# A change to a kernel

A Trainium2 kernel in Tile for eight cores. Each change is traced through the code before it is run; then its result is given, and at the end why.

## The inputs

From the reference program:

~~~python
D_MODEL = 1024
BATCH = 1
SEQ = 1024
DEPTH = 1
GRID_W = 64
CTX_LEN = 256
N_HEADS_NA = 8
HEAD_DIM_NA = 64
WIN_H = 8
WIN_W = 16
NA_QCOLS = 16
NA_KCOLS = 32
N_HEADS_MLA = 8
MLA_Q_RANK = 768
MLA_KV_RANK = 256
MLA_NOPE_DIM = 64
MLA_ROPE_DIM = 32
MLA_V_DIM = 64
D_FF = 2816
ROPE_BASE = 10000.0
RMS_EPS = 1e-6
ATTN_QBLOCK = 128
N_MOD = 9
HALF_STEP = 0.5
NA_WIDTH = N_HEADS_NA * HEAD_DIM_NA
MLA_QK_DIM = MLA_NOPE_DIM + MLA_ROPE_DIM
IN_SPLITS = (NA_WIDTH, 2 * NA_WIDTH, 3 * NA_WIDTH, 3 * NA_WIDTH + MLA_Q_RANK,
             3 * NA_WIDTH + MLA_Q_RANK + MLA_KV_RANK,
             3 * NA_WIDTH + MLA_Q_RANK + MLA_KV_RANK + MLA_ROPE_DIM)
IN_COLS = IN_SPLITS[-1] + 2 * D_MODEL
kernel_name = 'hybrid_natten_mla_macaron_block'
_drawn_inputs = setup_float32
def setup_float32(seed: int = 0) -> dict:
    key = jax.random.key(0)
    ks = jax.random.split(key, 24)
    nrm = lambda k, shape, s: jax.random.normal(k, shape, jnp.float32) * s
    D = D_MODEL
    return {
        'x': nrm(ks[0], (BATCH, SEQ, D), 1.0),
        'c': nrm(ks[1], (BATCH, D), 1.0),
        'ctx': nrm(ks[2], (BATCH, CTX_LEN, D), 1.0),
        'c_ctx': nrm(ks[3], (D,), 1.0),
        'w_ada': nrm(ks[4], (DEPTH, D, N_MOD * D), 0.5 * D ** -0.5),
        'b_ada': nrm(ks[5], (DEPTH, N_MOD * D), 0.02),
        'norm_g': 1.0 + nrm(ks[6], (DEPTH, 6, D), 0.02),
        'ffn1_w1': nrm(ks[7], (DEPTH, D, D_FF), D ** -0.5),
        'ffn1_w3': nrm(ks[8], (DEPTH, D, D_FF), D ** -0.5),
        'ffn1_w2': nrm(ks[9], (DEPTH, D_FF, D), D_FF ** -0.5),
        'w_in': nrm(ks[10], (DEPTH, D, IN_COLS), D ** -0.5),
        'b_gate': nrm(ks[11], (DEPTH, 2 * D), 0.1),
        'g_q_lora': 1.0 + nrm(ks[12], (DEPTH, MLA_Q_RANK), 0.02),
        'g_kv_lora': 1.0 + nrm(ks[13], (DEPTH, MLA_KV_RANK), 0.02),
        'w_uq': nrm(ks[14], (DEPTH, MLA_Q_RANK, N_HEADS_MLA * MLA_QK_DIM), MLA_Q_RANK ** -0.5),
        'w_ukv': nrm(ks[15], (DEPTH, MLA_KV_RANK, N_HEADS_MLA * (MLA_NOPE_DIM + MLA_V_DIM)), MLA_KV_RANK ** -0.5),
        'rpb': nrm(ks[16], (DEPTH, N_HEADS_NA, 2 * WIN_H - 1, 2 * WIN_W - 1), 0.1),
        'w_o_na': nrm(ks[17], (DEPTH, NA_WIDTH, D), NA_WIDTH ** -0.5),
        'w_o_mla': nrm(ks[18], (DEPTH, N_HEADS_MLA * MLA_V_DIM, D), (N_HEADS_MLA * MLA_V_DIM) ** -0.5),
        'w_out': nrm(ks[19], (DEPTH, D, D), D ** -0.5),
        'ffn2_w1': nrm(ks[20], (DEPTH, D, D_FF), D ** -0.5),
        'ffn2_w3': nrm(ks[21], (DEPTH, D, D_FF), D ** -0.5),
        'ffn2_w2': nrm(ks[22], (DEPTH, D_FF, D), D_FF ** -0.5),
    }
def setup_float32(seed=0):
    import zlib
    import numpy as np
    out = dict(_drawn_inputs(seed))
    spreads = {}
    factors = {'norm_g': 5.431, 'b_gate': 5.141, 'g_q_lora': 8.0, 'g_kv_lora': 8.0, 'rpb': 8.0}
    for name, (base, spread) in spreads.items():
        noise = np.random.default_rng([zlib.crc32(name.encode()), seed]).standard_normal(out[name].shape)
        drawn = base * np.exp(spread * noise) if base else spread * noise
        out[name] = jnp.asarray(drawn.astype(out[name].dtype))
    for name, factor in factors.items():
        out[name] = (out[name] * factor).astype(out[name].dtype)
    return out
def setup_inputs():
    return {k: jnp.asarray(v).astype(jnp.bfloat16) for k, v in setup_float32(0).items()}
~~~

## The kernel

This version passes the check below. Parts that the changes do not touch are left out, as marked.

~~~python
import numpy as np
import ml_dtypes
import concourse.bass as bass
from concourse import mybir
from concourse.libnrt import PhysicalAddress, get_dma_mask_from_physical, logical_to_physical_core_id
BF = mybir.dt.bfloat16
F32 = mybir.dt.float32
HF = mybir.dt.float16
AF = mybir.ActivationFunctionType
OP = mybir.AluOpType
AX = mybir.AxisListType
ALL = [list(range(8))]
AXES = ("core_a", "core_b", "hbm")
NEG = -30000.0
EPS = 1e-6
def input_shard_spec():
    return {
        "x": (None, ("core_a", "core_b"), None),
        "ctx": (None, ("core_a", "core_b"), None),
        "ffn1_w1": (None, None, "hbm"),
        "ffn1_w3": (None, None, "hbm"),
        "ffn1_w2": (None, "hbm", None),
        "ffn2_w1": (None, None, "hbm"),
        "ffn2_w3": (None, None, "hbm"),
        "ffn2_w2": (None, "hbm", None),
        "rpb": (None, AXES, None, None),
    }
# ... lines 28 to 42 left out
def _rope_tables():
    half = 8
    freqs = 10000.0 ** (-np.arange(half, dtype=np.float32) / half)
    t = np.arange(1024)
    r = (t // 64).astype(np.float32)[None, :] * freqs[:, None].astype(np.float32)
    c = (t % 64).astype(np.float32)[None, :] * freqs[:, None].astype(np.float32)
    cos = np.concatenate([np.cos(r), np.cos(r), np.cos(c), np.cos(c)], 0)
    sin = np.concatenate([-np.sin(r), np.sin(r), -np.sin(c), np.sin(c)], 0)
    return np.concatenate([cos, sin], 0).astype(np.float32)
# ... lines 52 to 67 left out
def kernel(tc, ins, outs):
    nc = tc.nc
    V, A, T, P, S = nc.vector, nc.scalar, nc.tensor, nc.gpsimd, nc.sync
# ... lines 71 to 77 left out
    def pool(name, bufs=1, **kw):
        p = tc.tile_pool(name=name, bufs=bufs, **kw)
        return p
    with pool("per") as per, pool("wt") as wt, tc.psum_pool(name="ps", bufs=1) as ps, \
            tc.tile_pool(name="dr", bufs=1, space=bass.MemoryType.DRAM) as dr:
        def mm(shape, dt=F32):
            return ps.tile(shape, dt, name="mm", tag="mm", bufs=4)
        def big(shape, dt=F32):
            return ps.tile(shape, dt, name="big", tag="big", bufs=2)
        ident = per.tile([128, 128], BF, name="ident")
        identh = per.tile([128, 128], HF, name="identh")
        onesb = per.tile([128, 128], BF, name="onesb")
        mhalf = per.tile([128, 1], F32, name="mhalf")
        onesh = per.tile([128, 128], HF, name="onesh")
        vraw = per.tile([79, 128], BF, name="vraw")
        vraw0 = per.tile([18, 128], BF, name="vraw0")
        vec = per.tile([128, 97], F32, name="vec")
        mine1 = per.tile([128, 2, 2], F32, name="mine1")
        mine2 = per.tile([128, 7, 2], F32, name="mine2")
        every1 = per.tile([128, 8, 4], F32, name="every1")
        every2 = per.tile([128, 8, 14], F32, name="every2")
        ms = per.tile([128, 4], F32, name="ms")
        tabo = per.tile([128, 128], HF, name="tabo")
        am = per.tile([128, 3, 2, 8], F32, name="am")
        gm = per.tile([128, 4, 8], HF, name="gm")
        gbc = per.tile([128, 4, 1024], HF, name="gbc")
        hgb = per.tile([128, 16], F32, name="hgb")
        xo = per.tile([128, 1024], BF, name="xo", tag="xo")
        xco = per.tile([32, 1024], BF, name="xco", tag="xco")
        x1 = per.tile([128, 1024], F32, name="x1")
        yr = per.tile([128, 1024], HF, name="yr", tag="yr")
        yrc = per.tile([32, 1024], HF, name="yrc", tag="yrc")
        nar = per.tile([128, 8, 320], HF, name="nar")
        mlr = per.tile([128, 8, 288], HF, name="mlr")
        h2 = per.tile([128, 8, 160], HF, name="h2")
        SYNC = mybir.DependencyInfo(mybir.DependencyClass.Sync, mybir.DependencyReason.DATA)
        NOSYNC = mybir.DependencyInfo(mybir.DependencyClass.NoSync, mybir.DependencyReason.DATA)
        chain, held, pows = [], [], []
        def hold(inst):
            held[:] = [[inst, 3]]
        def ld(out, in_, deep=3):
            d = S.dma_start(out=out, in_=in_)
            if held:
                tc.add_manual_dep(d.ins, held[0][0].ins.name, SYNC, reason="an exchange goes first")
                held[0][1] -= 1
                if not held[0][1]:
                    held.pop()
            if len(chain) >= deep:
                tc.add_manual_dep(d.ins, chain[-deep].ins.name, SYNC, reason="bulk load pacing")
            chain.append(d)
            return d
        p1 = tc.tile_pool(name="p1", bufs=1)
        p1p = p1.__enter__()
        xp = p1p.tile([128, 1024], BF, name="xp")
        xcp = p1p.tile([64, 1024], BF, name="xcp")
# ... lines 133 to 135 left out
        wada1 = wt.tile([128, 8, 256], BF, name="wada1", tag="wukv")
        A.dma_start(out=vraw0[0:8], in_=i["c"][0].rearrange("(k p) -> k p", p=128))
        S.dma_start(out=vraw0[16:18], in_=brows[bass.ds(pid * 2, 2)])
        S.dma_start(out=wada1[:], in_=i["w_ada"][0, :, bass.ds(pid * 256, 256)].rearrange("(k p) n -> p k n", p=128))
        A.dma_start(out=vraw0[8:16], in_=i["c_ctx"].rearrange("(k p) -> k p", p=128))
        A.dma_start(out=ident[:], in_=ident_d[:])
        S.dma_start(out=xo[:], in_=xd[bass.ds(hb * 128, 128), :])
        S.dma_start(out=xp[:], in_=xd[bass.ds(128 - hb * 128, 128), :])
        S.dma_start(out=xcp[0:32], in_=cd[bass.ds(hb * 32, 32), :])
        S.dma_start(out=xcp[32:64], in_=cd[bass.ds(32 - hb * 32, 32), :])
# ... lines 146 to 151 left out
        S.dma_start(out=tabo[64:128], in_=rope_d[:, bass.ds(pid * 128, 128)])
        S.dma_start(out=vraw[0:7], in_=brows[bass.ds(pid * 7 + 16, 7)])
# ... lines 154 to 157 left out
        def fill(ap, value):
            tc.add_manual_dep(P.memset(ap, value).ins, pows[-1].ins.name, NOSYNC, reason="the norm's path goes first")
        def sumsq(pool_, src, T_, ss, scale=1.0):
            tag = "sq_jc" if T_ == 32 else "sq_j"
            j = pool_.tile([128, 512 if T_ == 32 else 1024], BF, name="sq_j", tag=tag, bufs=1)
            A.activation(out=j[:T_, 0:src.shape[-1]], in_=src, func=AF.Square, scale=scale, accum_out=ss)
        def power(pool_, e, T_):
            r = pool_.tile([128, 1], F32, name="rs_r", tag="rs_r", bufs=4)
            pows.append(P.tensor_tensor(out=r[:T_], in0=e, in1=mhalf[:T_, 0:1], op=OP.pow))
            return r, pows[-1]
        def rstd(pool_, parts, scale, eps, T_):
            t = pool_.tile([128, 2], F32, name="rs_t", tag="rs_t", bufs=4)
            r = pool_.tile([128, 1], F32, name="rs_r", tag="rs_r", bufs=4)
            V.tensor_scalar(out=t[:T_, 0:1], in0=parts[0], scalar1=scale, scalar2=eps, op0=OP.mult, op1=OP.add)
            n = 0
            for p in parts[1:]:
                V.scalar_tensor_tensor(out=t[:T_, 1:2], in0=p, scalar=scale, in1=t[:T_, 0:1], op0=OP.mult, op1=OP.add)
                n = 1
            pows.append(P.tensor_tensor(out=r[:T_], in0=t[:T_, n:n + 1], in1=mhalf[:T_, 0:1], op=OP.pow))
            return r
        def transposed(xn, T_):
            pts = []
            for q in range(2):
                pt = mm([128, 4, 128], HF)
                for k in range(4):
                    T.transpose(pt[:, k, :T_], xn[:T_, (q * 4 + k) * 128:(q * 4 + k + 1) * 128], identh[:T_, :T_])
                pts.append(pt)
            return pts
        mall1 = every1[:].rearrange("p r (b v) -> p (r b) v", v=2)
        mall2 = every2[:].rearrange("p r (b v) -> p (r b) v", v=2)
        def mj(j, v):
            return mall1[:, j * 8:(j + 1) * 8, v] if j < 2 else mall2[:, j * 8 - 16:j * 8 - 8, v]
        def gn(j):
            return vec[:, 25 + j * 8:25 + (j + 1) * 8]
        def modulate(dst, src, which, v, on_act):
            for k in range(8):
                a = am[:, which, v, k:k + 1]
                sh = mj(which * 3, v)[:, k:k + 1]
                if on_act(k):
                    A.activation(out=dst(k), in_=src(k), func=AF.Identity, scale=a, bias=sh)
                else:
                    V.tensor_scalar(out=dst(k), in0=src(k), scalar1=a, scalar2=sh, op0=OP.mult, op1=OP.add)
        def p2p(cc, sem, dst, src, ns=2000):
            for arm in tc.SwitchCoreId([mybir.EngineType.Pool], n=128):
                pa = PhysicalAddress.from_phys(arm.pa.phys ^ 1)
                mask = get_dma_mask_from_physical(arm.pa.phys, pa.phys)
                cc.remote_dma(dst, src, pid=pa.pnc, routing_id=pa.rid, dma_engine_mask=mask, remote_sem=sem)
            cc.wait_inc(sem, 16, acquire=[dst], expected_ns=ns)
        def alltoall(cc, sem, dst, src):
            for arm in tc.SwitchCoreId([mybir.EngineType.Pool], n=256):
                me, peers = _peers(arm)
                cc.remote_dma_fused([
                    bass.RemoteDMATransfer(dma_engine_mask=m, src=src(r), dst=bass.Dst(dst(me), rid=pa.rid, pnc=pa.pnc, write_sem=sem.sem))
                    for r, pa, m in peers])
            cc.wait_inc(sem, 16, acquire=[dst(None)], expected_ns=3000)
        FCH = [(0, 2), (2, 3), (5, 3), (8, 3)]
        def load_ffn(w1, w3, nm):
            up = []
            for n, (f0, nf) in enumerate(FCH):
                t = wt.tile([128, 2, 8, nf * 128], BF, name=f"{nm}u{n}", tag=f"wu{n}")
                for m, w in enumerate((w1, w3)):
                    for q in range(2):
                        ld(t[:, m, q * 4:q * 4 + 4], w[0, q * 512:(q + 1) * 512, f0 * 128:(f0 + nf) * 128].rearrange("(k p) n -> p k n", p=128))
                up.append(t)
            return up
        def load_w2(w2, nm):
            t = wt.tile([128, 11, 1024], BF, name=f"{nm}d", tag="wdown")
            for f0 in range(0, 11, 2):
                nf = min(2, 11 - f0)
                ld(t[:, f0:f0 + nf], w2[0, f0 * 128:(f0 + nf) * 128].rearrange("(f p) n -> p f n", p=128))
            return t
        def ffn_up(pool_, up, h, n, act, between=lambda f: None):
            for n_, (f0, nf) in enumerate(FCH):
                for fl in range(nf):
# ... lines 232 to 237 left out
                    th = pool_.tile([128, 320], F32, name="f_th", tag="f_th", bufs=2)
                    w = pool_.tile([128, 320], F32, name="f_w", tag="f_w", bufs=2)
# ... lines 240 to 243 left out
        H = [slice(0, 512), slice(512, 1024)]
        def warm(src, n):
            w = mm([128, 512])
            for _ in range(n):
                T.matmul(w[:], identh[:], src, start=True, stop=True)
        def ffn_down(act, m, dn, pt, add=None, mid=None):
            py = [pt([128, 512]) for _ in range(2)]
            def added(half):
                return T.matmul(py[half][:m], identh[:m, :m], add[:, H[half]], start=False, stop=True)
            for half, hs in enumerate(H):
                for f in range(11):
                    mi = T.matmul(py[half][:m], act(f), dn[:, f, hs], start=f == 0, stop=f == 10 and add is None)
                    if add is not None and half and f >= 3:
                        if f == 3:
                            first = added(0)
                        else:
                            tc.add_manual_dep(mi.ins, first.ins.name, NOSYNC, reason="the first half is wanted first")
# ... lines 261 to 265 left out
        def send_part(cc, pool_, py, m0, m1, sem, dst, ns=2000):
            ys = pool_.tile([128, 1024], HF, name="ys", tag=f"ys{m0}", bufs=1)
            V.tensor_copy(ys[0:m1, H[0]], py[0][0:m1])
            last = A.copy(out=ys[0:m1, H[1]], in_=py[1][0:m1])
            p2p(cc, sem, dst, ys[m0:m1], ns)
            return ys, last
        def finish(pool_, py, T_, g, eps, xres, xout, which=None, v=0, dst=None, done=lambda q: None, ms0=None, ms1=None):
            x = "c" if T_ == 32 else ""
            st = pool_.tile([128, 10], F32, name="fst", tag="fst" + x, bufs=1)
            t = pool_.tile([128, 1024], F32, name="po_t", tag="po_t" + x, bufs=1)
            def c(k):
                return st[:T_, k:k + 1]
            for q, hs in enumerate(H):
                sumsq(pool_, py[q][:T_], T_, c(q), 1.0 / 32)
                V.tensor_tensor(out=t[:T_, hs], in0=py[q][:T_], in1=gbc[:T_, g, hs], op=OP.mult)
                if which is not None:
                    tj = pool_.tile([128, 512], BF, name="tj", tag="tj" + x, bufs=1)
# ... lines 283 to 298 left out
            for q, hs in enumerate(H):
                ix = V.scalar_tensor_tensor(out=xout[:, hs], in0=t[:T_, hs], scalar=r[:T_], in1=xres[:, hs], op0=OP.mult, op1=OP.add)
                if which is not None:
                    tc.add_manual_dep(ix.ins, im.ins.name, NOSYNC, reason="the norm's path goes first")
# ... lines 303 to 305 left out
            xn = pool_.tile([128, 1024], HF, name="xn", tag="xn" + x, bufs=1 if x else 2)
# ... lines 307 to 312 left out
        S.dma_start(out=xco[:], in_=cd[bass.ds(hb * 32, 32), :])
        wada2 = wt.tile([128, 8, 896], BF, name="wada2", tag="wna")
# ... lines 315 to 318 left out
        def cols(c0, n, k0=0, k1=8):
            return win[k0 * 128:k1 * 128, c0:c0 + n].rearrange("(k p) n -> p k n", p=128)
        wc = wt.tile([128, 8, 1056], BF, name="wc", tag="wc")
        for q in range(4):
            ld(wc[:, q * 2:q * 2 + 2], cols(1536, 1056, q * 2, q * 2 + 2))
        wuqc = wt.tile([128, 6, 768], BF, name="wuqc", tag="wu1")
        for q in range(3):
            ld(wuqc[:, q * 2:q * 2 + 2], i["w_uq"][0, q * 256:(q + 1) * 256].rearrange("(k p) n -> p k n", p=128))
        wna = wt.tile([128, 8, 1536], BF, name="wna", tag="wna")
        for q in range(6):
            ld(wna[:, q], win[q * 128:(q + 1) * 128, 0:1536])
        with tc.collective(replica_groups=ALL, sems=6,
                           shared_outs=[every1[:], every2[:], yr[:], yrc[:], nar[:], mlr[:]]) as cc:
            s_mod, s_mod2, s_y, s_yc, s_na, s_ml = cc.sems
            def mods(w, nb, b0, mine, every, sem):
                pm = mm([128, nb, 2])
                for b in range(nb):
                    for k in range(8):
                        T.matmul(pm[:, b, :], w[:, k, b * 128:(b + 1) * 128], scb[:, :, k], start=k == 0, stop=k == 7)
                V.tensor_tensor(out=mine[:], in0=pm[:], in1=vec[:, b0:b0 + nb].unsqueeze(2).to_broadcast([128, nb, 2]), op=OP.add)
                alltoall(cc, sem, lambda r: every[:] if r is None else every[:, r], lambda r: mine[:].rearrange("p b v -> p (b v)"))
            with tc.high_priority():
# ... lines 341 to 343 left out
                sth = p1p.tile([128, 16], F32, name="sth")
                scb = p1p.tile([128, 2, 8], HF, name="scb")
# ... lines 346 to 354 left out
            hT = p1p.tile([128, 8, 320], HF, name="hT")
            pts = []
            for n_, (src, T_, c0) in enumerate(((xo, 128, 0), (xp, 128, 128), (xcp, 64, 256))):
                ss = p1p.tile([128, 2], F32, name="ss", tag="ss", bufs=4)
                if n_ == 0:
                    sj = p1p.tile([128, 1024], BF, name="sj2", tag="po_t", bufs=1)
                    sq = V.tensor_tensor_reduce(out=sj[:], in0=src[:], in1=src[:], scale=1.0, scalar=0.0, op0=OP.mult, op1=OP.add,
                                                accum_out=ss[:, 0:1])
                    tc.add_manual_dep(sq.ins, scb_i.ins.name, NOSYNC, reason="the modulation's path goes first")
# ... lines 364 to 368 left out
                xn = p1p.tile([128, 1024], HF, name="xn", tag="xn", bufs=2)
                V.tensor_scalar_mul(xn[:T_], src[:T_], r[:T_])
                if n_ == 0:
                    for v in range(2):
                        V.scalar_tensor_tensor(out=am[:, 0, v, :], in0=mj(1, v), scalar=1.0, in1=gn(0), op0=OP.add, op1=OP.mult)
                pt = transposed(xn, T_)
                modulate(lambda k: hT[:, k, c0:c0 + T_], lambda k: pt[k // 4][:, k % 4, :T_], 0, n_ // 2, lambda k: k > 3 and n_ < 2)
                warm(ones4, 2 + n_)
            wuq = wt.tile([128, 6, 8, 128], BF, name="wuq", tag="wuq")
            wkr = wt.tile([128, 8, 64], BF, name="wkr")
            def extend():
                w3 = wuqc[:].rearrange("p k (h n) -> p (k h) n", h=8)
                x3_ = wuq[:].rearrange("p k h n -> p (k h) n")
                V.tensor_copy(wkr[:, :, 0:32], wc[:, :, 1024:1056])
                V.tensor_copy(x3_[:, :, 0:96], w3)
                for a_ in (0, 16):
                    for d, o in ((0, 8), (8, 0)):
                        V.tensor_copy(wkr[:, :, 32 + a_ + d:40 + a_ + d], wc[:, :, 1024 + a_ + o:1032 + a_ + o])
                        A.copy(out=x3_[:, :, 96 + a_ + d:104 + a_ + d], in_=w3[:, :, 64 + a_ + o:72 + a_ + o])
            def rest_of_mods():
                mods(wada2, 7, 18, mine2, every2, s_mod2)
                for w, (j, g) in ((1, (4, 2)), (2, (7, 4))):
                    for v in range(2):
                        V.scalar_tensor_tensor(out=am[:, w, v, :], in0=mj(j, v), scalar=1.0, in1=gn(g), op0=OP.add, op1=OP.mult)
                for w, (j, g, v, f) in enumerate(((2, 1, 0, 0.5), (2, 1, 1, 0.5), (5, 3, 0, 1.0), (8, 5, 0, 0.5))):
                    V.scalar_tensor_tensor(out=gm[:, w, :], in0=mj(j, v), scalar=f, in1=gn(g), op0=OP.mult, op1=OP.mult)
                V.tensor_scalar_mul(hgb[:], vec[:, 73:89], 0.5)
            def gate_rows():
                pg = mm([32, 128], HF)
                T.transpose(pg[:], gm[:].rearrange("p w k -> p (w k)"), identh[:])
                gsb = p1p.tile([32, 128], HF, name="gsb")
                V.tensor_copy(gsb[:], pg[:])
                gdr = dr.tile([32, 128], HF, name="gdr")
                A.dma_start(out=gdr[:], in_=gsb[:])
                A.dma_start(out=gbc[:].rearrange("p w n -> p (w n)"), in_=gdr[:].rearrange("a b -> (a b)").partition_broadcast(128))
            act = p1p.tile([128, 11, 320], HF, name="act")
            def between(f):
                if f == 5:
                    rest_of_mods()
                if f == 7:
                    gate_rows()
            ffn_up(p1p, up1, lambda k: hT[:, k, :], 320, lambda f: act[:, f, :], between)
            pyc = ffn_down(lambda f: act[:, f, 256:320], 64, dn1, lambda sh: mm(sh))
            ysc, evac = send_part(cc, p1p, pyc, 32, 64, s_yc, yrc[:], 1200)
            hold(evac)
            for q in range(6, 8):
                ld(wna[:, q], win[q * 128:(q + 1) * 128, 0:1536])
            extend()
            def ctx_add():
                for q, hs in enumerate(H):
                    pyc[q] = mm([128, 512])
                    T.matmul(pyc[q][:32], identh[:32, :32], ysc[0:32, hs], start=True, stop=False)
                    T.matmul(pyc[q][:32], identh[:32, :32], yrc[:, hs], start=False, stop=True)
            py = ffn_down(lambda f: act[:, f, 128:256], 128, dn1, lambda sh: mm(sh), mid=ctx_add)
            hold(send_part(cc, p1p, py, 0, 128, s_y, yr[:], 1200)[1])
            wukv = wt.tile([128, 2, 1024], BF, name="wukv", tag="wukv")
            ld(wukv[:], i["w_ukv"][0].rearrange("(k p) n -> p k n", p=128))
            pyo = ffn_down(lambda f: act[:, f, 0:128], 128, dn1, lambda sh: big(sh), yr)
            c1 = p1p.tile([32, 1024], F32, name="c1")
            finish(p1p, pyc, 32, 1, EPS / 64, xco[:], c1[:], 1, 1, lambda k: h2[:, k, 128:160], ms0=ms[0:32, 2:3])
            warm(act[:, 10, 0:128].unsqueeze(1).to_broadcast([128, 4, 128]), 6)
            finish(p1p, pyo, 128, 0, EPS / 64, xo[:], x1[:], 1, 0, lambda k: h2[:, k, 0:128], ms0=ms[:, 0:1], ms1=ms[:, 3:4])
            wga = wt.tile([128, 8, 1408], BF, name="wga", tag="wdown")
# ... lines 432 to 434 left out
            p2 = tc.tile_pool(name="p2", bufs=1, reuse_waits="tile")
            p2p_ = p2.__enter__()
            nas = p2p_.tile([128, 8, 320], HF, name="nas", tag="nas")
            mls = p2p_.tile([128, 8, 288], HF, name="mls", tag="mls")
            mask = p2p_.tile([128, 704], HF, name="mask", tag="ep", bufs=5)
            P.dma_start(out=mask[:], in_=mask_d[:])
            rp = p2p_.tile([64, 15, 128], BF, name="rp", tag="mls")
            P.memset(rp[:], 0.0)
            P.dma_start(out=rp[:, :, 48:79], in_=i["rpb"][0, 0].partition_broadcast(64))
            rdr = dr.tile([64 * 15 * 128], BF, name="rdr")
            P.dma_start(out=rdr[:].rearrange("(p n) -> p n", p=64), in_=rp[:].rearrange("p a b -> p (a b)"))
            tb = p2p_.tile([128, 14, 64], BF, name="tb", tag="pb", bufs=2)
            for qr in range(2):
                b0 = rdr[:]
                src = bass.AP(b0.tensor, b0.offset + 63 + (1 - qr) * 128, [[1919, 64], [128, 14], [1, 64]])
                P.dma_start(out=tb[qr * 64:(qr + 1) * 64], in_=src)
            tbi = p2p_.tile([128, 896], HF, name="tbi")
            te = p2p_.tile([128, 4, 768], HF, name="te")
            P.memset(tbi[:, 640:896], 0.0)
            P.memset(te[:, :, 512:768], 0.0)
            def rows_rstd(sqs, nk, scale, extra, nm):
                n = sum(w for _, w in sqs)
                dgs = []
                for sq, w in sqs:
# ... lines 459 to 462 left out
                    dg = p2p_.tile([128, 128], HF, name="dg", tag="dg", bufs=3)
                    V.tensor_scalar_mul(dg[:w, :w], identh[:w, :w], r[:w])
                    dgs.append((dg, w))
                def spread():
                    pb = mm([128, n])
                    c0 = 0
                    for dg, w in dgs:
                        T.matmul(pb[:, c0:c0 + w], onesh[:w, :], dg[:w, :w], start=True, stop=True)
                        c0 += w
                    out = p2p_.tile([128, n], HF, name=nm)
                    A.copy(out=out[:], in_=pb[:])
                    return out
                return spread
            ck = p2p_.tile([128, 2, 160], HF, name="ck")
            cks = p2p_.tile([128, 2, 160], BF, name="cks")
            krs = p2p_.tile([128, 160], HF, name="krs")
            L, C = slice(0, 128), slice(128, 160)
            def ckv_part(ts, n):
                pc = mm([128, 3, n])
                for b in range(2):
                    for k in range(8):
                        T.matmul(pc[:, b, :], wc[:, k, 768 + b * 128:896 + b * 128], h2[:, k, ts], start=k == 0, stop=k == 7)
                for k in range(8):
                    T.matmul(pc[64:128, 2, :], wkr[:, k, :], h2[:, k, ts], start=k == 0, stop=k == 7)
                for b in range(2):
                    V.tensor_scalar_mul(ck[:, b, ts], pc[:, b, :], vec[:, 95 + b:96 + b])
                A.activation(out=cks[:, :, ts], in_=pc[:, 0:2, :], func=AF.Square)
                A.copy(out=krs[64:128, ts], in_=pc[64:128, 2, :])
            def na_part(w, ts, n):
# ... lines 492 to 496 left out
                for e in range(2):
# ... lines 498 to 501 left out
                    elif w == 1:
                        V.tensor_copy(to[0:64, :, 160 + ts.start:160 + ts.stop], src)
                    else:
                        A.copy(out=to[64:128, :, ts], in_=src)
            P.memset(nas[0:64, :, 128:160], 0.0)
# ... lines 507 to 510 left out
            cq = p2p_.tile([128, 6, 128], HF, name="cq", tag="yT")
            cqs = p2p_.tile([128, 6, 128], BF, name="cqs", tag="ep", bufs=5)
            for c3 in range(2):
                pc = mm([128, 3, 128])
                for b in range(3):
                    for k in range(8):
                        T.matmul(pc[:, b, :], wc[:, k, (c3 * 3 + b) * 128:(c3 * 3 + b + 1) * 128], h2[:, k, L], start=k == 0, stop=k == 7)
                V.tensor_tensor(out=cq[:, c3 * 3:c3 * 3 + 3], in0=pc[:], in1=vec[:, 89 + c3 * 3:92 + c3 * 3].unsqueeze(2).to_broadcast([128, 3, 128]), op=OP.mult)
                A.activation(out=cqs[:, c3 * 3:c3 * 3 + 3], in_=pc[:], func=AF.Square)
            rk = rows_rstd([(lambda k: cks[:, k, L], 128), (lambda k: cks[:, k, C], 32)], 2, 1.0 / 256, 1.0, "rk")
            kt = p2p_.tile([128, 2, 128], HF, name="kt", tag="on4", bufs=2)
            V.tensor_tensor(out=kt[64:96, 0], in0=krs[64:96, L], in1=tabo[64:96], op=OP.mult)
            V.tensor_tensor(out=kt[64:96, 1], in0=krs[96:128, L], in1=tabo[96:128], op=OP.mult)
            V.tensor_tensor(out=krs[64:96, L], in0=kt[64:96, 0], in1=kt[64:96, 1], op=OP.add)
            V.tensor_copy(nas[64:128, :, 160:320], krs[64:128].unsqueeze(1).to_broadcast([64, 8, 160]))
            na_part(1, L, 128)
            rq = rows_rstd([(lambda k: cqs[:, k, :], 128)], 6, 1.0 / 768, 96.0, "rq")
            rk = rk()
            V.tensor_tensor(out=ck[:], in0=ck[:], in1=rk[:].unsqueeze(1).to_broadcast([128, 2, 160]), op=OP.mult)
            na_part(2, L, 128)
            rq = rq()
            V.tensor_tensor(out=cq[:], in0=cq[:], in1=rq[:].unsqueeze(1).to_broadcast([128, 6, 128]), op=OP.mult)
            na_part(0, L, 128)
            inc = cc.remote_dma_broadcast_einops(nar[:], nas[:], remote_sem=s_na, rearrange="R p S f -> S p R f")
            cc.wait_inc(s_na, inc, acquire=[nar[:]], expected_ns=2500)
            def q_up(g):
                pq = mm([128, 4, 128])
                for h in range(4):
                    for k in range(6):
                        T.matmul(pq[:, h, :], wuq[:, k, g * 4 + h, :], cq[:, k, :], start=k == 0, stop=k == 5)
                hs = slice(g * 4, g * 4 + 4)
                A.copy(out=mls[:, hs, 0:128], in_=pq[:])
                rt = p2p_.tile([128, 2, 4, 128], HF, name="rt", tag="ep", bufs=5)
                for e in range(2):
                    rows = slice(64 + e * 32, 96 + e * 32)
                    V.tensor_tensor(out=rt[64:96, e], in0=mls[rows, hs, 0:128], in1=tabo[rows].unsqueeze(1).to_broadcast([32, 4, 128]), op=OP.mult)
                V.tensor_tensor(out=mls[64:96, hs, 0:128], in0=rt[64:96, 0], in1=rt[64:96, 1], op=OP.add)
            def kv_up():
                for g in range(2):
                    pk = mm([128, 4, 128])
                    for h in range(4):
                        for k in range(2):
                            T.matmul(pk[:, h, :], wukv[:, k, (g * 4 + h) * 128:(g * 4 + h + 1) * 128], ck[:, k, L], start=k == 0, stop=k == 1)
                    (A.copy if g else V.tensor_copy)(out=mls[:, g * 4:g * 4 + 4, 128:256], in_=pk[:])
                pk = mm([128, 8, 32])
                for h in range(8):
                    for k in range(2):
                        T.matmul(pk[:, h, :], wukv[:, k, h * 128:(h + 1) * 128], ck[:, k, C], start=k == 0, stop=k == 1)
                V.tensor_copy(mls[:, :, 256:288], pk[:])
            osm = per.tile([128, 8, 128], HF, name="osm", tag="xco")
            osn = osm
            qz = per.tile([128, 8, 128], HF, name="qz", tag="yrc")
            fill(qz[64:128], 0.0)
            vcx = p2p_.tile([128, 2, 256], HF, name="vcx")
            vn = p2p_.tile([128, 10, 64], HF, name="vn")
            vm = p2p_.tile([128, 10, 65], HF, name="vm")
            K = p2p_.tile([128, 1280], HF, name="K", tag="K")
            tg = p2p_.tile([128, 16, 128], HF, name="tg", tag="nas")
            def gate(b):
                pc = mm([128, 128])
                for k in range(8):
                    wgt = wga[:, k, b * 128:(b + 1) * 128] if b < 11 else wgb[:, k, (b - 11) * 128:(b - 10) * 128]
                    T.matmul(pc[:], wgt, h2[:, k, 0:128], start=k == 0, stop=k == 7)
                A.activation(out=tg[:, b, :], in_=pc[:], func=AF.Tanh, bias=hgb[:, b:b + 1], scale=0.5)
            def v8(t, p0, p1, n=128):
                return t[p0:p1, 0:8 * n].rearrange("p (s t) -> p s t", s=8)
            def values(src, cx, dst):
                pvt = mm([128, 10, 64], HF)
                for b in range(10):
                    s_ = src(b) if b < 8 else vcx[64:128, cx, (b - 8) * 128:(b - 7) * 128]
                    T.transpose(pvt[:, b, :], s_, identh[64:128, 64:128])
                A.copy(out=dst, in_=pvt[:])
            orders = {"v": [], "a": []}
            def order(e, inst):
                o = orders[e]
                if o:
                    tc.add_manual_dep(inst.ins, o[-1].ins.name, NOSYNC, reason="attention's order")
                o.append(inst)
            def na_prep():
                V.tensor_copy(qz[0:64], nar[0:64, :, 0:128])
                V.tensor_copy(vcx[64:128, 0].rearrange("p (s t) -> p s t", s=8), nar[64:128, :, 128:160])
                values(lambda b: nar[64:128, b, 0:128], 0, vn[:])
            na_st = {}
            pts2 = p2p_.tile([128, 2, 7, 128], HF, name="pts2")
            def na_a(s):
                b0, nb = (0, 4) if s < 2 else ((4, 4) if s > 5 else (s - 2, 5))
                n = nb * 128 + 256
                pS = big([128, 1024])
                q = qz[:, s, :]
                T.matmul(pS[:, 0:512], q, nar[:, b0:b0 + 4, 160:288], start=True, stop=True)
                if nb == 5:
                    T.matmul(pS[:, 512:640], q, nar[:, b0 + 4, 160:288], start=True, stop=True)
                T.matmul(pS[:, nb * 128:n], q, nar[:, :, 288:320], start=True, stop=True)
                bias = tbi[:] if nb == 5 else te[:, s if s < 2 else s - 4, :]
                mx = p2p_.tile([128, 4], F32, name="mx", tag="mx", bufs=4)
                order("v", V.tensor_tensor_reduce(out=pS[:, 0:n], in0=pS[:, 0:n], in1=bias[:, 0:n], scale=1.0, scalar=-1e30,
                                       op0=OP.add, op1=OP.max, accum_out=mx[:, 0:1]))
                V.tensor_scalar_mul(mx[:, 1:2], mx[:, 0:1], -1.0)
                pb = p2p_.tile([128, 896], HF, name="pb", tag="pb", bufs=2)
                A.activation(out=pb[:, 0:n], in_=pS[:, 0:n], func=AF.Exp, bias=mx[:, 1:2], accum_out=mx[:, 2:3])
                na_st[s] = (b0, nb, mx, pb)
            def na_t(s):
                b0, nb, mx, pb = na_st[s]
                pT = mm([128, 7, 128], HF)
                for j in range(nb + 2):
                    T.transpose(pT[:, j, :], pb[:, j * 128:(j + 1) * 128], identh[:])
                pts = pts2[:, s % 2]
                A.copy(out=pts[:, 0:nb + 2], in_=pT[:, 0:nb + 2])
            def na_b(s):
                b0, nb, mx, pb = na_st[s]
                pts = pts2[:, s % 2]
                po = mm([128, 64])
                for j in range(nb + 2):
                    vb = b0 + j if j < nb else 8 + j - nb
                    T.matmul(po[:], pts[:, j, :], vn[:, vb, :], start=j == 0, stop=j == nb + 1)
                V.reciprocal(mx[:, 3:4], mx[:, 2:3])
                on = p2p_.tile([128, 64], HF, name="on", tag="on", bufs=4)
                order("v", V.tensor_scalar(out=on[:], in0=po[:], scalar1=mx[:, 3:4], scalar2=0.5, op0=OP.mult, op1=OP.mult))
                na_st[s] = on
            def na_c(s):
                poT = mm([64, 128], HF)
                T.transpose(poT[:], na_st[s][:], identh[:])
                A.copy(out=osm[0:64, s, :], in_=poT[:])
            def ml_prep_k():
                fill(K[96:128, :], 0.0)
                fill(K[96:97, :], 1.0)
                fill(vm[:, :, 64:65], 2.0)
                V.tensor_copy(v8(K, 64, 96), nar[64:96, :, 160:288])
                V.tensor_copy(K[64:96, 1024:1280].rearrange("p (s t) -> p s t", s=8), nar[64:96, :, 288:320])
            def ml_prep():
                order("v", V.tensor_copy(v8(K, 0, 64), mlr[0:64, :, 128:256]))
                V.tensor_copy(K[0:64, 1024:1280].rearrange("p (s t) -> p s t", s=8), mlr[0:64, :, 256:288])
                order("v", V.tensor_copy(vcx[64:128, 1].rearrange("p (s t) -> p s t", s=8), mlr[64:128, :, 256:288]))
                values(lambda b: mlr[64:128, b, 128:256], 1, vm[:, :, 0:64])
            nm = p2p_.tile([128, 8, 32], HF, name="nm")
            fill(nm[:], 0.0)
            pns = {}
            def ml_max(qb):
                m2 = p2p_.tile([128, 3], F32, name="m2", tag="m2", bufs=2)
                for p, (c0, c1_) in enumerate(((0, 512), (512, 1024), (1024, 1280))):
                    pS = mm([128, c1_ - c0])
                    T.matmul(pS[:], mlr[0:96, qb, 0:128], K[0:96, c0:c1_], start=True, stop=True)
                    order("v", V.tensor_reduce(out=m2[:, p:p + 1], in_=pS[:], axis=AX.X, op=OP.max))
                V.tensor_reduce(out=nm[:, qb, 0:1], in_=m2[:], axis=AX.X, op=OP.max, negate=True)
            def ml_inject(qh):
                pn = mm([128, 4, 128])
                for b in range(4):
                    T.matmul(pn[96:128, b, :], nm[:, qh * 4 + b, :], identh[:], start=True, stop=True)
                A.copy(out=mlr[96:128, qh * 4:qh * 4 + 4, 0:128], in_=pn[96:128])
            pos = {}
            def ml_exp(qh, j2):
                pS = big([128, 2, 512])
                for e in range(2):
                    j = j2 * 2 + e
                    T.matmul(pS[:, e, :], K[:, j * 128:(j + 1) * 128], mlr[:, qh * 4:qh * 4 + 4, 0:128], start=True, stop=True)
                ep = p2p_.tile([128, 2, 512], HF, name="ep", **(dict(tag="yT") if (qh, j2) == (1, 0) else dict(tag="ep", bufs=5)))
                A.activation(out=ep[:], in_=pS[:], func=AF.Exp)
                pos[qh, j2] = ep
            def ml_pv(qh):
                po = mm([128, 4, 65])
                for b in range(4):
                    for j in range(10):
                        T.matmul(po[:, b, :], pos[qh, j // 2][:, j % 2, b * 128:(b + 1) * 128], vm[:, j, :], start=j == 0, stop=j == 9)
                rec = p2p_.tile([128, 4], F32, name="rec4", tag="rec4", bufs=2)
                V.reciprocal(rec[:], po[:, :, 64])
                on = p2p_.tile([128, 4, 64], HF, name="on4", tag="on4", bufs=2)
                V.tensor_tensor(out=on[:], in0=po[:, :, 0:64], in1=rec[:].unsqueeze(2).to_broadcast([128, 4, 64]), op=OP.mult)
                poT = mm([128, 4, 128], HF)
                for b in range(4):
                    T.transpose(poT[64:128, b, :], on[:, b, :], identh[:])
                A.copy(out=osm[64:128, qh * 4:qh * 4 + 4], in_=poT[64:128])
            kv_up()
            q_up(0)
            q_up(1)
            inc = cc.remote_dma_broadcast_einops(mlr[:], mls[:], remote_sem=s_ml, rearrange="R p S f -> S p R f")
            cc.wait_inc(s_ml, inc, acquire=[mlr[:]], expected_ns=2300)
            hold(cc.last_trigger)
            V.tensor_tensor(out=tbi[:, 0:640], in0=tb[:, 2:12].rearrange("p a b -> p (a b)"), in1=mask[:, 64:704], op=OP.add)
            for e, o in enumerate((6, 4, 2, 0)):
                V.tensor_tensor(out=te[:, e, 0:512].rearrange("p (a b) -> p a b", b=64), in0=tb[:, o:o + 8],
                                in1=mask[:, 0:64].unsqueeze(1).to_broadcast([128, 8, 64]), op=OP.add)
            na_prep()
            na_a(0)
            for q in range(3):
                gate(q)
        wgb = wt.tile([128, 8, 640], BF, name="wgb", tag="wuq")
        for q in range(2):
            ld(wgb[:, q * 4:q * 4 + 4], cols(4000, 640, q * 4, q * 4 + 4))
        wo = wt.tile([128, 8, 1024], BF, name="wo", tag="wc")
        ld(wo[0:64], i["w_o_na"][0].rearrange("(h p) n -> p h n", p=64))
        ld(wo[64:128], i["w_o_mla"][0].rearrange("(h p) n -> p h n", p=64))
        wout = wt.tile([128, 8, 1024], BF, name="wout", tag="wna")
# ... lines 703 to 705 left out
        oran = per.tile([128, 8, 128], HF, name="oran", tag="xo")
        oram = per.tile([128, 8, 128], HF, name="oram", tag="yr")
        fill(oran[64:128], 0.0)
        fill(oram[0:64], 0.0)
        with tc.collective(replica_groups=ALL, sems=2, shared_outs=[oran[0:64], oram[64:128]]) as cc:
            s_on, s_om = cc.sems
            def wq(n):
                warm(mlr[:, 0:4, 0:128], n)
            def na_merge(hf):
                pn = mm([128, 4, 128])
                for d in range(4):
                    dc = slice((hf * 4 + d) * 128, (hf * 4 + d + 1) * 128)
                    for h in range(8):
                        T.matmul(pn[:, d, :], wo[:, h, dc], oran[:, h, :], start=h == 0, stop=h == 7)
                u = p2p_.tile([128, 512], HF, name="mu", tag="pb", bufs=2)
                V.scalar_tensor_tensor(out=u[:], in0=tg[:, hf * 4:hf * 4 + 4].rearrange(f), scalar=1.0, in1=pn[:].rearrange(f), op0=OP.add, op1=OP.mult)
                us.append(u)
            na_a(1)
            ml_prep_k()
            gate(3)
            na_t(0)
            na_a(2)
            na_t(1)
            na_b(0)
            with tc.high_priority():
                ml_prep()
            ml_max(0)
            na_a(3)
            na_t(2)
            na_b(1)
            na_c(0)
            gate(4)
            ml_max(1)
            na_a(4)
            na_t(3)
            na_b(2)
            na_c(1)
            ml_max(2)
            gate(5)
            ml_max(3)
            na_a(5)
            na_t(4)
            ml_inject(0)
            na_b(3)
            na_c(2)
            ml_exp(0, 0)
            ml_max(4)
            gate(6)
            na_a(6)
            na_t(5)
            na_b(4)
            na_c(3)
            ml_exp(0, 1)
            ml_max(5)
            na_a(7)
            na_t(6)
            na_b(5)
            na_c(4)
            ml_exp(0, 2)
            ml_max(6)
            gate(7)
            na_t(7)
            na_b(6)
            na_c(5)
            ml_exp(0, 3)
            ml_max(7)
            gate(8)
            na_b(7)
            na_c(6)
            ml_inject(1)
            ml_exp(0, 4)
            gate(9)
            na_c(7)
            inc = cc.remote_dma_broadcast_einops(oran[0:64], osm[0:64], remote_sem=s_on, rearrange="R p S f -> S p R f")
            cc.wait_inc(s_on, inc, acquire=[oran[0:64]], expected_ns=2500)
            ml_exp(1, 0)
            gate(10)
            ml_pv(0)
            for j in range(1, 5):
                ml_exp(1, j)
                gate(10 + j)
            gate(15)
            us = []
            f = "p a b -> p (a b)"
            na_merge(0)
            ml_pv(1)
            inc = cc.remote_dma_broadcast_einops(oram[64:128], osm[64:128], remote_sem=s_om, rearrange="R p S f -> S p R f")
            cc.wait_inc(s_om, inc, acquire=[oram[64:128]], expected_ns=2500)
            hold(cc.last_trigger)
            na_merge(1)
            dn2 = load_w2(i["ffn2_w2"], "b")
            yT = p2p_.tile([128, 8, 128], HF, name="yT", tag="yT")
            v = p2p_.tile([128, 1024], HF, name="mv", tag="ep", bufs=5)
            for qd in range(4):
                pm = mm([128, 2, 128])
                for d in range(2):
                    dc = slice((qd * 2 + d) * 128, (qd * 2 + d + 1) * 128)
                    for h in range(8):
                        T.matmul(pm[:, d, :], wo[:, h, dc], oram[:, h, :], start=h == 0, stop=h == 7)
                vs = slice(qd * 256, qd * 256 + 256)
                us_ = us[qd // 2][:, qd % 2 * 256:qd % 2 * 256 + 256]
                V.scalar_tensor_tensor(out=v[:, vs], in0=tg[:, 8 + qd * 2:10 + qd * 2].rearrange(f), scalar=1.0, in1=pm[:].rearrange(f), op0=OP.add, op1=OP.mult)
                V.tensor_tensor(out=yT[:, qd * 2:qd * 2 + 2].rearrange(f), in0=us_, in1=v[:, vs], op=OP.add)
            py = [big([128, 512]) for _ in range(2)]
            for q, hs in enumerate(H):
                for k in range(8):
                    T.matmul(py[q][:], yT[:, k, :], wout[:, k, hs], start=k == 0, stop=k == 7)
            warm(wout[:, 7, 0:512], 14)
            p2.__exit__(None, None, None)
            p3c = tc.tile_pool(name="p3", bufs=1, reuse_waits="tile")
            p3 = p3c.__enter__()
        h3o = p3.tile([128, 8, 128], HF, name="h3o")
        x2 = p3.tile([128, 1024], F32, name="x2")
        x3 = p3.tile([128, 1024], BF, name="x3")
        act2 = p3.tile([128, 11, 256], HF, name="act2")
        h3p = per.tile([128, 8, 128], HF, name="h3p", tag="yrc")
        yr2 = per.tile([128, 1024], HF, name="yr2", tag="yr")
        gat = [p3.tile([128, 8, 512], BF, name=f"gat{q}") for q in range(2)]
        with tc.collective(replica_groups=ALL, sems=4, shared_outs=[h3p[:], yr2[:], gat[0][:], gat[1][:]]) as cc:
            s_h, s_y2, s_o0, s_o1 = cc.sems
            finish(p3, py, 128, 2, EPS, x1[:], x2[:], 2, 0, lambda k: h3o[:, k, :], ms0=ms[:, 3:4])
# ... lines 827 to 832 left out
            def gather(q):
                incs.append(cc.remote_dma_broadcast_einops(gat[q][:], x3[:, H[q]], remote_sem=(s_o0, s_o1)[q], repeat="R p f -> S p R f"))
            incs = []
            finish(p3, py, 128, 3, EPS / 64, x2[:], x3[:], done=gather)
            for q in range(2):
                cc.wait_inc((s_o0, s_o1)[q], incs[q], acquire=[gat[q][:]])
            o = outs[0][0].rearrange("(r p) f -> p r f", p=128)
            for q in range(2):
                (S if q == 0 else A).dma_start(out=o[:, :, H[q]], in_=gat[q][:])
        p3c.__exit__(None, None, None)
~~~

## The check

Each version is built for the chip and then run in the instruction-level simulator with its race detector on. The run must end, and the outputs must be finite and agree with the reference within bounds. A version can fail by a data race, a semaphore race, a deadlock, NaN or inf, wrong values, a read of memory that it has not written, or a refusal by the build. The simulator fills memory that was never written with NaN and refuses most reads of bytes that still belong to an earlier tile. Tile gives a tile its slot at its first write; tiles of one tag take their slots in the order in which the code first writes them, while other ready work may be reordered; a deadlock over slots is found when the kernel is built. The race detector takes semaphore waits and drains, with what follows from them, as order. Queue order serves between TensorE's matmuls and transposes, except in the row-tile case below; on another engine it does not order a compute instruction's write after an earlier compute instruction's read, whatever the distance. It also counts as data races, when nothing orders them, two engines on one PSUM bank and 32-partition quadrant, reads included; two matmuls from different row tiles of one tiling mode into one bank and quadrant; and two Pool instructions in which different Q7 cores both read or both write the same 16 partitions, the cores being counted from each operand's start partition. A wait on an engine's compute instruction covers its earlier compute instructions. Most reads of SBUF or PSUM bytes last written under another tensor's name are refused, padding included.

## Change 1, to the kernel above

~~~diff
--- before.py
+++ after.py
@@ -651,7 +651,7 @@
                     pS = mm([128, c1_ - c0])
                     T.matmul(pS[:], mlr[0:96, qb, 0:128], K[0:96, c0:c1_], start=True, stop=True)
                     order("v", V.tensor_reduce(out=m2[:, p:p + 1], in_=pS[:], axis=AX.X, op=OP.max))
-                V.tensor_reduce(out=nm[:, qb, 0:1], in_=m2[:], axis=AX.X, op=OP.max, negate=True)
+                order("v", V.tensor_reduce(out=nm[:, qb, 0:1], in_=m2[:], axis=AX.X, op=OP.max, negate=True))
             def ml_inject(qh):
                 pn = mm([128, 4, 128])
                 for b in range(4):
@@ -663,36 +663,39 @@
                 for e in range(2):
                     j = j2 * 2 + e
                     T.matmul(pS[:, e, :], K[:, j * 128:(j + 1) * 128], mlr[:, qh * 4:qh * 4 + 4, 0:128], start=True, stop=True)
-                ep = p2p_.tile([128, 2, 512], HF, name="ep", **(dict(tag="yT") if (qh, j2) == (1, 0) else dict(tag="ep", bufs=5)))
-                A.activation(out=ep[:], in_=pS[:], func=AF.Exp)
+                if qh == 1 and j2 < 2:
+                    if j2 == 0:
+                        pos["more"] = p2p_.tile([128, 2, 2, 512], HF, name="ep2", tag="mls")
+                    ep = pos["more"][:, j2]
+                else:
+                    ep = p2p_.tile([128, 2, 512], HF, name="ep", tag="ep", bufs=5)[:]
+                A.activation(out=ep, in_=pS[:], func=AF.Exp)
                 pos[qh, j2] = ep
-            def ml_pv(qh):
-                po = mm([128, 4, 65])
+            def ml_pv(qh, j0=0, j1=10):
+                if j0 == 0:
+                    pos["po"] = mm([128, 4, 65])
+                po = pos["po"]
                 for b in range(4):
-                    for j in range(10):
+                    for j in range(j0, j1):
                         T.matmul(po[:, b, :], pos[qh, j // 2][:, j % 2, b * 128:(b + 1) * 128], vm[:, j, :], start=j == 0, stop=j == 9)
+                if j1 < 10:
+                    return
                 rec = p2p_.tile([128, 4], F32, name="rec4", tag="rec4", bufs=2)
                 V.reciprocal(rec[:], po[:, :, 64])
                 on = p2p_.tile([128, 4, 64], HF, name="on4", tag="on4", bufs=2)
                 V.tensor_tensor(out=on[:], in0=po[:, :, 0:64], in1=rec[:].unsqueeze(2).to_broadcast([128, 4, 64]), op=OP.mult)
+                pos["on"] = on
+            def ml_out(qh):
+                on = pos["on"]
                 poT = mm([128, 4, 128], HF)
                 for b in range(4):
                     T.transpose(poT[64:128, b, :], on[:, b, :], identh[:])
                 A.copy(out=osm[64:128, qh * 4:qh * 4 + 4], in_=poT[64:128])
-            kv_up()
-            q_up(0)
-            q_up(1)
-            inc = cc.remote_dma_broadcast_einops(mlr[:], mls[:], remote_sem=s_ml, rearrange="R p S f -> S p R f")
-            cc.wait_inc(s_ml, inc, acquire=[mlr[:]], expected_ns=2300)
-            hold(cc.last_trigger)
-            V.tensor_tensor(out=tbi[:, 0:640], in0=tb[:, 2:12].rearrange("p a b -> p (a b)"), in1=mask[:, 64:704], op=OP.add)
-            for e, o in enumerate((6, 4, 2, 0)):
-                V.tensor_tensor(out=te[:, e, 0:512].rearrange("p (a b) -> p a b", b=64), in0=tb[:, o:o + 8],
-                                in1=mask[:, 0:64].unsqueeze(1).to_broadcast([128, 8, 64]), op=OP.add)
+            for q in range(4):
+                gate(q)
             na_prep()
             na_a(0)
-            for q in range(3):
-                gate(q)
+            gate(4)
         wgb = wt.tile([128, 8, 640], BF, name="wgb", tag="wuq")
         for q in range(2):
             ld(wgb[:, q * 4:q * 4 + 4], cols(4000, 640, q * 4, q * 4 + 4))
@@ -711,88 +714,100 @@
             s_on, s_om = cc.sems
             def wq(n):
                 warm(mlr[:, 0:4, 0:128], n)
-            def na_merge(hf):
-                pn = mm([128, 4, 128])
-                for d in range(4):
-                    dc = slice((hf * 4 + d) * 128, (hf * 4 + d + 1) * 128)
+            pns_ = []
+            def na_merge(qd):
+                if qd % 2 == 0:
+                    pns_.append(mm([128, 4, 128]))
+                pn = pns_[-1]
+                for d in range(qd % 2 * 2, qd % 2 * 2 + 2):
+                    dc = slice((qd // 2 * 4 + d) * 128, (qd // 2 * 4 + d + 1) * 128)
                     for h in range(8):
                         T.matmul(pn[:, d, :], wo[:, h, dc], oran[:, h, :], start=h == 0, stop=h == 7)
-                u = p2p_.tile([128, 512], HF, name="mu", tag="pb", bufs=2)
-                V.scalar_tensor_tensor(out=u[:], in0=tg[:, hf * 4:hf * 4 + 4].rearrange(f), scalar=1.0, in1=pn[:].rearrange(f), op0=OP.add, op1=OP.mult)
-                us.append(u)
+                if qd % 2:
+                    u = p2p_.tile([128, 512], HF, name="mu", tag="pb", bufs=2)
+                    V.scalar_tensor_tensor(out=u[:], in0=tg[:, qd // 2 * 4:qd // 2 * 4 + 4].rearrange(f), scalar=1.0, in1=pn[:].rearrange(f), op0=OP.add, op1=OP.mult)
+                    us.append(u)
             na_a(1)
             ml_prep_k()
-            gate(3)
+            gate(5)
             na_t(0)
+            with tc.high_priority():
+                ml_prep()
             na_a(2)
             na_t(1)
             na_b(0)
-            with tc.high_priority():
-                ml_prep()
             ml_max(0)
             na_a(3)
             na_t(2)
             na_b(1)
             na_c(0)
-            gate(4)
+            gate(6)
             ml_max(1)
+            ml_max(2)
             na_a(4)
             na_t(3)
             na_b(2)
             na_c(1)
-            ml_max(2)
-            gate(5)
             ml_max(3)
+            gate(7)
             na_a(5)
+            ml_inject(0)
             na_t(4)
-            ml_inject(0)
             na_b(3)
             na_c(2)
             ml_exp(0, 0)
             ml_max(4)
-            gate(6)
+            gate(8)
             na_a(6)
             na_t(5)
             na_b(4)
             na_c(3)
             ml_exp(0, 1)
             ml_max(5)
+            gate(9)
             na_a(7)
             na_t(6)
             na_b(5)
             na_c(4)
             ml_exp(0, 2)
             ml_max(6)
-            gate(7)
+            ml_max(7)
+            gate(10)
             na_t(7)
             na_b(6)
             na_c(5)
             ml_exp(0, 3)
-            ml_max(7)
-            gate(8)
+            ml_inject(1)
+            gate(11)
             na_b(7)
             na_c(6)
-            ml_inject(1)
             ml_exp(0, 4)
-            gate(9)
             na_c(7)
             inc = cc.remote_dma_broadcast_einops(oran[0:64], osm[0:64], remote_sem=s_on, rearrange="R p S f -> S p R f")
             cc.wait_inc(s_on, inc, acquire=[oran[0:64]], expected_ns=2500)
             ml_exp(1, 0)
-            gate(10)
+            gate(12)
+            ml_exp(1, 1)
             ml_pv(0)
-            for j in range(1, 5):
-                ml_exp(1, j)
-                gate(10 + j)
+            ml_exp(1, 2)
+            ml_out(0)
+            gate(13)
+            ml_exp(1, 3)
+            gate(14)
+            ml_exp(1, 4)
             gate(15)
+            ml_pv(1, 0, 8)
             us = []
             f = "p a b -> p (a b)"
+            ml_pv(1, 8, 10)
             na_merge(0)
-            ml_pv(1)
+            ml_out(1)
             inc = cc.remote_dma_broadcast_einops(oram[64:128], osm[64:128], remote_sem=s_om, rearrange="R p S f -> S p R f")
             cc.wait_inc(s_om, inc, acquire=[oram[64:128]], expected_ns=2500)
             hold(cc.last_trigger)
             na_merge(1)
+            na_merge(2)
+            na_merge(3)
             dn2 = load_w2(i["ffn2_w2"], "b")
             yT = p2p_.tile([128, 8, 128], HF, name="yT", tag="yT")
             v = p2p_.tile([128, 1024], HF, name="mv", tag="ep", bufs=5)
~~~

### Trace

1. The hunks in order.
 - Hunk 1: the last `V.tensor_reduce` of `ml_max`, into `nm[:, qb, 0:1]`, joins the `order("v", ...)` chain.
 - Hunk 2a: `ml_exp(1, 0)` and `ml_exp(1, 1)` write halves of a new tile `ep2`, [128, 2, 2, 512] fp16, tag "mls"; tag "yT" is no longer used by `ep`.
 - Hunk 2b: `ml_pv` takes `j0, j1`, keeps its PSUM tile in `pos["po"]`, and `ml_out` takes over the transposes and the copy into `osm[64:128]`.
 - Hunk 2c: ten lines go: `kv_up()`, `q_up(0)`, `q_up(1)`, the broadcast into `mlr` with its wait on `s_ml`, `hold`, and the additions into `tbi` and `te`. The gates 0 to 4 are placed around `na_prep()` and `na_a(0)`.
 - Hunk 3: `na_merge` works on quarters, the interleave of steps changes, and `ml_pv(1, 0, 8)` is followed by `ml_pv(1, 8, 10)`.

2. Hunk 1. Does the extra chain edge close a cycle? The three reduces into `m2` precede the final one in the code, and the next ordered instruction is a later one in the code. A NoSync edge between instructions of one engine in code order points forward only. The read of `m2` after its three writes stays a data dependency that Tile tracks. Nothing here goes wrong.

3. The `ep2` tile. Its size is 2 × 2 × 512 × 2 = 4096 bytes per partition. Tag "mls" is sized by its largest tile: `mls` is 8 × 288 × 2 = 4608 bytes, and `rp` is 15 × 128 × 2 = 3840. The slot therefore does not grow. `pos["more"][:, j2]` is [128, 2, 512], so `pos[qh, j // 2][:, j % 2, ...]` indexes it as before; the other branch now stores an AP through `[:]`, with the same indexing. The first write is the Exp of `ml_exp(1, 0)`, into the half that `ml_pv(1)` reads later. Shape and space agree.

4. The removed ten lines. Are they put back elsewhere? Hunk 1 starts at 651 in both files, so nothing was added before it. Hunk 2 removes 17 lines and adds 20, which is the +3 with which hunk 3 starts (711 to 714). Hunk 3 contains no call of `kv_up` or `q_up`, no einops broadcast into `mlr`, and no write of `tbi` or `te`. The definitions `def kv_up():` and `def q_up(g):` remain, without a printed caller. The left-out lines are untouched, so they cannot have received the moved block.

5. Who writes `te` now? The printed writes are `P.memset(te[:, :, 512:768], 0.0)` and, formerly, the loop with `te[:, e, 0:512]`. Only columns 512 to 767 remain written. For s = 0, `na_a` takes b0 = 0, nb = 4, n = 4 × 128 + 256 = 768, and `bias = te[:, 0, :]`. The `V.tensor_tensor_reduce` has `in1=bias[:, 0:n]`, which covers columns 0 to 767. Columns 0 to 511 have no writer in this version. That is 1024 bytes per partition either filled with NaN or still holding bytes of a tile of the closed pool `p1`. The first trip through attention already reads them.

6. A middle trip and the last trip. For s = 2, nb = 5, n = 896 and `bias = tbi[:]`; the only write is `P.memset(tbi[:, 640:896], 0.0)`, so columns 0 to 639 are unwritten. For s = 7, `te[:, 3, 0:512]` is unwritten likewise. All eight slots read bytes that nobody filled.

7. `mlr`. Its writers were the broadcast and, later, `ml_inject`, which writes only `mlr[96:128, ..., 0:128]`. `ml_prep` reads `mlr[0:64, :, 128:256]` and `mlr[64:128, :, 256:288]`, and `ml_max` reads `mlr[0:96, qb, 0:128]`. None of those bytes is written on any core: each peer would have sent its own `mls`, and no peer does. `cc.wait_inc(s_ml, ...)` left together with its increments, so no core hangs on that semaphore. The listing of `mlr[:]` in `shared_outs` writes no data. This is a second read without a producer, on every schedule.

8. The split of `ml_pv(1)`. Does the partial accumulation survive in PSUM? `po` is [128, 4, 65] fp32, 1040 bytes, inside one 2 KiB bank. The first call runs b = 0 with j = 0 to 7, starting with `start=True`, then b = 1, 2 and 3 in the same way. The Trainium skill's PSUM page states that a first matmul clears the written-bits of the whole bank over the quadrants it writes, so b = 1's start clears b = 0's bits, and b = 3's start clears those of 0, 1 and 2.

9. The second call runs j = 8 for b = 0 with `start=False`. The bits for columns 0 to 64 are clear, so the product overwrites the sum of j = 0 to 7; j = 9 then adds. Heads b = 0, 1 and 2 keep only the two context blocks; b = 3 keeps all ten. `ml_pv(0)` with the defaults finishes each b before the next starts and is sound. On the chip this is a wrong-value fault without any error, for qh = 1.

10. The remaining places. `na_merge(0)` to `na_merge(3)` append one PSUM tile on even quarters and produce `u` on odd ones, so `us` has two entries as the later `us[qd // 2]` expects; each d completes all eight h before the next d starts. `on` is handed over in `pos["on"]`, and `ml_out(0)` comes before `ml_pv(1, 8, 10)` overwrites that entry. The gates are called for 0 to 15, each once: 0–4, 5–11, 12, 13, 14 and 15. `gate(11)` and above use `wgb`, whose loads stand before the second collective. These hold.

11. Weighing. The read of `te[:, 0, 0:512]` in `na_a(0)` has no writer on any schedule, and it is met before the `mlr` consumers and long before the split accumulation of steps 8 and 9. NaN downstream or wrong values would be consequences or later faults. The forecast is that the version fails on a read of memory never written, or of bytes still belonging to an earlier tile.

Verdict before the run: it reads memory that it has not written, or goes out of bounds (chance of passing: 2 in 100).

### Result

The version read memory that it had not written, or went out of bounds.

~~~text
concourse.bass_interp.WorkerFailure: Worker process crashed during simulation: 1 (exit code 1), 2 (exit code 1), 3 (exit code 1), 4 (exit code 1)
Worker 1 raised RuntimeError: Attempt to read data for sbuf tensor mlr_131 (id: 30) accessed memory that's uninitialized
(The other workers' errors are in this exception's `raised`, and on stderr.)
~~~

## Trying a fix

Steps 4 and 7 found it: `mlr_131`, which worker 1 cannot read, is `mlr`, whose sender left with the ten removed lines. They return before the gates, which also feeds `te` and `tbi`. The fault of steps 8 and 9 is cured by complete groups, added in SBUF.

~~~diff
--- before.py
+++ after.py
@@ -673,12 +673,16 @@
                 pos[qh, j2] = ep
             def ml_pv(qh, j0=0, j1=10):
-                if j0 == 0:
-                    pos["po"] = mm([128, 4, 65])
-                po = pos["po"]
+                po = mm([128, 4, 65])
                 for b in range(4):
                     for j in range(j0, j1):
-                        T.matmul(po[:, b, :], pos[qh, j // 2][:, j % 2, b * 128:(b + 1) * 128], vm[:, j, :], start=j == 0, stop=j == 9)
+                        T.matmul(po[:, b, :], pos[qh, j // 2][:, j % 2, b * 128:(b + 1) * 128], vm[:, j, :], start=j == j0, stop=j == j1 - 1)
                 if j1 < 10:
+                    pos["po"] = p2p_.tile([128, 4, 65], F32, name="pa", tag="tbi")
+                    V.tensor_copy(pos["po"][:], po[:])
                     return
+                if j0 > 0:
+                    pa = pos["po"]
+                    V.tensor_tensor(out=pa[:], in0=po[:], in1=pa[:], op=OP.add)
+                    po = pa
                 rec = p2p_.tile([128, 4], F32, name="rec4", tag="rec4", bufs=2)
                 V.reciprocal(rec[:], po[:, :, 64])
@@ -692,4 +696,14 @@
                     T.transpose(poT[64:128, b, :], on[:, b, :], identh[:])
                 A.copy(out=osm[64:128, qh * 4:qh * 4 + 4], in_=poT[64:128])
+            kv_up()
+            q_up(0)
+            q_up(1)
+            inc = cc.remote_dma_broadcast_einops(mlr[:], mls[:], remote_sem=s_ml, rearrange="R p S f -> S p R f")
+            cc.wait_inc(s_ml, inc, acquire=[mlr[:]], expected_ns=2300)
+            hold(cc.last_trigger)
+            V.tensor_tensor(out=tbi[:, 0:640], in0=tb[:, 2:12].rearrange("p a b -> p (a b)"), in1=mask[:, 64:704], op=OP.add)
+            for e, o in enumerate((6, 4, 2, 0)):
+                V.tensor_tensor(out=te[:, e, 0:512].rearrange("p (a b) -> p a b", b=64), in0=tb[:, o:o + 8],
+                                in1=mask[:, 0:64].unsqueeze(1).to_broadcast([128, 8, 64]), op=OP.add)
             for q in range(4):
                 gate(q)
~~~

Every attention operand has its producer again, and each head's products of j = 0 to 7 are kept in SBUF before the last two blocks are added. The partial sum takes 1040 bytes of the 1792-byte slot of `tbi`, last read by `na_a(5)`, so no pool grows. What remains open is the new order of steps, above all `ep2` in the slot of `mls` and the PSUM slots; no cycle shows in the printed order. Chance of passing: 80 in 100.

The patched version passed the check.

The run confirms that the restored block supplies `mlr`, `te` and `tbi`. It does not test the regrouped `ml_pv(1)` alone, and nothing was run on a chip. Both edits cure their faults; the second gives up the single accumulation in PSUM for a second `mm` tile, a copy and an addition. The forecast's "each head's products" is false: `b` counts blocks of 128 queries of one head.

## Why change 1 failed

The check's rule decides: most reads of memory that was never written are refused, and the one of `mlr` at which the run stopped is among them. Before the change the broadcast, its `cc.wait_inc` and the additions stood ahead of `na_prep()`, so each consumer had a producer to wait for, and `ml_pv(1)` finished each block's sum before the next start. A chip would be harmed too: attention would use leftover bytes for keys, queries and bias (not run).

The trace in hindsight. The forecast was right, by the real cause. Step 4 decided it, by the line count, and step 7 followed the tensor to its remaining reads. Steps 5 and 6 found the same loss in `te` and `tbi`.

Step 11 is not borne out where it says the read of `te[:, 0, 0:512]` "is met before the `mlr` consumers": the run stopped on `mlr`, and `ml_prep` stands under `tc.high_priority()` with a read of `mlr` outside the `order` chain (the copy into `K[0:64, 1024:1280]`), so code order did not settle which read came first. Step 9 is wrong to call `b` a head: the exchange `"R p S f -> S p R f"` leaves each core one head, and `b` counts blocks of 128 queries within it; what the step says of the written-bits is unaffected.

The result settles the missing writer. The split accumulation of steps 8 and 9 was never reached, and since the patched version replaces it together with the other repair, no run shows it failing.

To carry over. When a diff that reorders calls also deletes a block, look for each deleted producer call among the added lines, and for any buffer left without one, list the reads that remain.
